# A change to a kernel

A Trainium2 kernel in raw Bass. Each change is traced through the code before it is run; then its result is given, and at the end why.

## The inputs

From the reference program:

~~~python
D_MODEL = 1024
BATCH = 1
SEQ = 2048
DEPTH = 1
DEC_BATCH = 8
DEC_SEQ = 1
PAST_LEN = 2048
PAGE_SIZE = 128
N_HEADS = 8
QK_NOPE = 128
QK_ROPE = 64
V_DIM = 128
Q_RANK = 256
KV_RANK = 128
ATT_WIDTH = N_HEADS * V_DIM
SOFTMAX_SCALE = (QK_NOPE + QK_ROPE) ** -0.5
ROPE_BASE = 10000.0
Q_BLOCK = 128
NEG_INF = -1e30
POOL_WINDOWS = (2, 4, 8, 16)
N_POOL_GROUPS = 4
POOL_GROUP_DIM = 128
POOL_WIDTH = N_POOL_GROUPS * POOL_GROUP_DIM
POOL_HIST = 15
EPS = 1e-6
OFF_KV = Q_RANK
OFF_KR = OFF_KV + KV_RANK
OFF_ZA = OFF_KR + QK_ROPE
OFF_UP = OFF_ZA + ATT_WIDTH
OFF_ZP = OFF_UP + POOL_WIDTH
OFF_GA = OFF_ZP + POOL_WIDTH
OFF_GP = OFF_GA + D_MODEL
IN_COLS = OFF_GP + D_MODEL
SPLIT_POINTS = (OFF_KV, OFF_KR, OFF_ZA, OFF_UP, OFF_ZP, OFF_GA, OFF_GP)
kernel_name = "mla_pool_gated_hybrid_step"
_drawn_inputs = setup_inputs
def setup_inputs(seed: int = 0) -> dict:
    key = jax.random.key(seed)
    ks = jax.random.split(key, 24)
    n_pages = PAST_LEN // PAGE_SIZE
    n_used = DEC_BATCH * n_pages
    n_phys = n_used + n_used // 4
    def nrm(k, shape, scale):
        return jax.random.normal(k, shape, dtype=jnp.float32) * scale
    def gain(k, shape):
        return 1.0 + 0.05 * jax.random.normal(k, shape, dtype=jnp.float32)
    page_table = jax.random.permutation(ks[0], n_phys)[:n_used].reshape(DEC_BATCH, n_pages).astype(jnp.int32)
    return {
        "x_prompt": nrm(ks[1], (BATCH, SEQ, D_MODEL), 1.0),
        "x_sample": nrm(ks[2], (DEC_BATCH, DEC_SEQ, D_MODEL), 1.0),
        "cache_ckv": nrm(ks[3], (DEPTH, n_phys, PAGE_SIZE, KV_RANK), 1.0),
        "cache_krope": nrm(ks[4], (DEPTH, n_phys, PAGE_SIZE, QK_ROPE), 1.0),
        "state_pool": nrm(ks[5], (DEPTH, DEC_BATCH, POOL_HIST, POOL_WIDTH), 1.0),
        "page_table": page_table,
        "g_pre": gain(ks[6], (DEPTH, D_MODEL)),
        "w_in": nrm(ks[7], (DEPTH, D_MODEL, IN_COLS), D_MODEL ** -0.5),
        "g_q": gain(ks[8], (DEPTH, Q_RANK)),
        "w_uq": nrm(ks[9], (DEPTH, Q_RANK, N_HEADS * (QK_NOPE + QK_ROPE)), Q_RANK ** -0.5),
        "g_kv": gain(ks[10], (DEPTH, KV_RANK)),
        "w_uk": nrm(ks[11], (DEPTH, KV_RANK, N_HEADS, QK_NOPE), KV_RANK ** -0.5),
        "w_uv": nrm(ks[12], (DEPTH, KV_RANK, N_HEADS, V_DIM), KV_RANK ** -0.5),
        "w_o_att": nrm(ks[13], (DEPTH, ATT_WIDTH, D_MODEL), ATT_WIDTH ** -0.5),
        "w_pool": nrm(ks[14], (DEPTH, N_POOL_GROUPS, POOL_GROUP_DIM, POOL_GROUP_DIM), POOL_GROUP_DIM ** -0.5),
        "pool_scale": gain(ks[15], (DEPTH, POOL_WIDTH)),
        "w_o_pool": nrm(ks[16], (DEPTH, POOL_WIDTH, D_MODEL), POOL_WIDTH ** -0.5),
        "w_out": nrm(ks[17], (DEPTH, D_MODEL, D_MODEL), D_MODEL ** -0.5),
        "g_final": gain(ks[18], (D_MODEL,)),
    }
def setup_inputs(seed=0):
    import zlib
    import numpy as np
    out = dict(_drawn_inputs(seed))
    spreads = {}
    factors = {'cache_ckv': 5.279, 'cache_krope': 8.0, 'g_q': 8.0, 'pool_scale': 4.223}
    for name, (base, spread) in spreads.items():
        noise = np.random.default_rng([zlib.crc32(name.encode()), seed]).standard_normal(out[name].shape)
        drawn = base * np.exp(spread * noise) if base else spread * noise
        out[name] = __import__('jax').numpy.asarray(drawn.astype(out[name].dtype))
    for name, factor in factors.items():
        out[name] = (out[name] * factor).astype(out[name].dtype)
    return out
~~~

## The kernel

This version passes the check below. Parts that the changes do not touch are left out, as marked.

~~~python
from contextlib import ExitStack
import numpy as np
import concourse.bass as bass
from concourse import mybir
f32 = mybir.dt.float32
f32r = mybir.dt.float32r
i32 = mybir.dt.int32
ALU = mybir.AluOpType
ACT = mybir.ActivationFunctionType
AX = mybir.AxisListType
P = 128
D = 1024
KD = D // P
SEQ = 2048
NDEC = 8
NH = 8
NOPE = 128
ROPE = 64
R = 128
QR = 256
KQ = QR // P
PAST = 2048
PAGE = 128
NPAGES = PAST // PAGE
NPHYS = NDEC * NPAGES + NDEC * NPAGES // 4
NG = 4
# ... lines 27 to 29 left out
SCALE = float((NOPE + ROPE) ** -0.5)
NEG = -1e30
PT = SEQ // P
NT = PT + 1
ROWS = NT * P
LAT = QR + R + ROPE
ABS = NH * R
QROPE = NH * ROPE
# ... lines 38 to 47 stand in the diff
NC = -(-(SEQ + NDEC) // T)
TOK = NC * T
NSUB = -(-T // P)
BLOCKS = tuple(min(P, T - s * P) for s in range(NSUB))
WHOLE = T // P
REST = T - WHOLE * P
TAIL = 23
LAST = SEQ - (NC - 1) * T
def split(e, low, source, high):
    return e.tensor_tensor(low, source, high.bitcast(f32), ALU.subtract)
# ... lines 58 to 62 left out
    for sem, value in waits:
# ... lines 64 to 71 left out
    for sem, value in counts:
# ... lines 73 to 75 left out
def three_products(pe, out, stationary, moving, depth, first=True, last=True):
    for k in range(depth):
        for a, b in ((0, 0), (0, 1), (1, 0)):
            mm = pe.matmul(out, stationary(a, k), moving(b, k),
# ... lines 80 to 82 left out
def project(nc, io, keep):
    with ExitStack() as ctx:
        def sb(name, shape, dt=f32):
            return ctx.enter_context(nc.sbuf_tensor("a_" + name, shape, dt))
        def sem(name):
            return ctx.enter_context(nc.semaphore("a_" + name))
        ident, kt, kv = keep["ident"], keep["kt"], keep["kv"]
        ps = [ctx.enter_context(nc.psum_tensor(f"a_ps{n}", [P, 512], f32)) for n in range(8)]
# ... lines 91 to 98 left out
        half = sb("half", [P, 2])
# ... lines 100 to 118 left out
        stat = sb("stat", [P, 12])
# ... lines 120 to 134 left out
        q_ok, qabs_ok, qrot_ok = sem("q_ok"), sem("qabs_ok"), sem("qrot_ok")
# ... lines 136 to 140 left out
        def steps(e, step, columns=lambda: None, prepare=lambda: None):
# ... lines 142 to 230 left out
            def columns():
                act.wait_ge(wlat_in, 16)
                for half in range(2):
                    act.activation(wlat[:, 0, 4 * half:4 * half + 4, :], wlat_f[:, 4 * half:4 * half + 4, :],
                                   ACT.Copy).then_inc(wq_hi, 1)
# ... lines 236 to 283 left out
            def columns():
                for half in range(2):
                    dve.wait_ge(wq_hi, half + 1)
                    at = slice(4 * half, 4 * half + 4)
                    low = split(dve, wlat[:, 1, at, :], wlat_f[:, at, :], wlat[:, 0, at, :])
                low.then_inc(weights_ok, 1)
# ... lines 290 to 355 left out
        def _(pe):
            def prepare():
                pe.wait_ge(wq_in, 48)
                for k in range(KQ):
                    for a in range(2):
                        for hh in range(4):
                            head = 4 * a + hh
                            mm = pe.matmul(ps[4 + 2 * a + k][:, hh * R:hh * R + R], wuq_t[:, head, k * P:k * P + P],
# ... lines 364 to 366 left out
            def step(i, pre, new, mid, old):
                if mid:
# ... lines 369 to 373 left out
                    for k in range(4):
                        mm = pe.transpose(ps_norm[:, k * P:k * P + P], norm[:, k * P:k * P + P], ident[:, :])
                    mm.then_inc(nt_ok, 1)
                if old:
                    o = i - 3
                    for a in range(2):
                        wait(pe, qabs_ok, 2 * o + 2)
                        for hh in range(4):
                            c = (4 * a + hh) * R
                            mm = pe.transpose(ps_q[a][:, hh * P:hh * P + P], qabs[:, c:c + R], ident[:, :])
# ... lines 384 to 392 left out
                if old:
                    wait(pe, qrot_ok, o + 1)
                    for hh in range(NH // 2):
                        mm = pe.transpose(ps_q[2][:, hh * P:hh * P + P],
                                          qrot[:, 2 * hh:2 * hh + 2, :].rearrange("p h c -> p (h c)"), ident[:, :])
                    mm.then_inc(qt_ok, 1)
                if pre:
                    wait(pe, h_ok, i + 1)
                    wait(pe, hf_ok, 2 * i)
                    for k in range(KD):
                        mm = pe.transpose(ps_x[k // 4][:, k % 4 * P:k % 4 * P + P], h[:, k * P:k * P + P], ident[:, :])
# ... lines 404 to 417 left out
def attend_orders():
# ... lines 419 to 423 left out
    scores = [("S", u, h, c) for u in range(units) for h in range(HG) for c in range(chunks(u))]
# ... lines 425 to 488 left out
    done, orders = {}, {e: [] for e in queues}
    now = {e: 0.0 for e in queues}
    while any(q for e in queues for q in queues[e]):
        engine = min((e for e in queues if any(queues[e])), key=lambda e: now[e])
        ready, later = None, []
        for queue in queues[engine]:
            if queue:
# ... lines 496 to 498 left out
                at = max(times, default=-1.0) + 0.1
# ... lines 500 to 507 left out
        step = ready.pop(0)
# ... lines 509 to 512 left out
def attend(nc, io, keep, early):
    with ExitStack() as ctx:
        def sb(name, shape, dt=f32):
            return ctx.enter_context(nc.sbuf_tensor("b_" + name, shape, dt))
        def sem(name):
            return ctx.enter_context(nc.semaphore("b_" + name))
        ident, kt, kv, mask = keep["ident"], keep["kt"], keep["kv"], keep["mask"]
        ps = [ctx.enter_context(nc.psum_tensor(f"b_ps{n}", [P, 512], f32)) for n in range(8)]
        ps_s, ps_t, ps_o = ps[0:NS], ps[NS:NS + NTB], ps[6:8]
# ... lines 522 to 524 left out
        pt = [sb(f"pt{n}", [P, 2, HG * P], f32r) for n in range(NPT)]
        ol = [sb(f"ol{n}", [P, HG * P]) for n in range(2)]
        top = sb("top", [P, 2 * HG, 4])
        low = sb("low", [P, 2 * HG, 4])
        bias = sb("bias", [P, 2 * HG])
        total = sb("total", [P, 2 * HG, 2])
        both = sb("both", [P, 2 * HG])
        inverse = sb("inverse", [P, 2 * HG])
        q_in = [sem("q_in0"), sem("q_in1")]
        q_hi, q_half, q_ok = sem("q_hi"), sem("q_half"), sem("q_ok")
        s_ok, s_sb, bias_ok, exp_ok, inv_ok, p_ok = (
            sem("s_ok"), sem("s_sb"), sem("bias_ok"), sem("exp_ok"), sem("inv_ok"), sem("p_ok"))
# ... lines 537 to 546 stand in the diff
        for kind in "STVEP":
            for n, step in enumerate(x for order in orders.values() for x in order if x[0] == kind):
                number[step] = n
        parts = lambda u: -(-(u // NGRP + 1) // PART)
        tiles = lambda u: u // NGRP + 1
        chunks = lambda u: -(-tiles(u) // 4)
        last_turn = lambda u: number["T", u, tiles(u) - 1] + 1
# ... lines 554 to 556 left out
        def _(sp):
            def load_q(u):
                i, g = u // NGRP, u % NGRP
                if u >= 2:
                    sp.wait_ge(q_hi, 2 * (u - 1))
                    sp.wait_ge(q_ok, u - 1)
                at = 2 * HG
                sp.dma_start(qf[u % 2][:, 0, :, :], io["q"][i, :, HG * g:HG * g + HG, :]).then_inc(q_in[u % 2], 16)
                for half in range(2):
                    pairs = io["q"][i, ROPE * half:ROPE * half + ROPE, at + 2 * g:at + 2 * g + 2, :]
                    for copy in range(2):
                        sp.dma_start(qf[u % 2][ROPE * copy:ROPE * copy + ROPE, 1, half:HG:2, :],
                                     pairs).then_inc(q_in[u % 2], 16)
# ... lines 570 to 572 left out
            sp.dma_start(pages[:, :], io["pages"]).then_inc(pages_in, 16)
            sp.dma_start(run[:, :], io["page_part"]).then_inc(pages_in, 16)
            sp.wait_ge(q_zero, 1)
            sp.dma_start(q[:, 0, :, :], io["q"][NT - 1, :, 0:NH, 0:NDEC]).then_inc(dq_in, 16)
            for half in range(2):
                for copy in range(2):
                    sp.dma_start(q[ROPE * copy:ROPE * copy + ROPE, 1 + copy, half:NH:2, :],
                                 io["q"][NT - 1, ROPE * half:ROPE * half + ROPE, NH:NH + NH // 2, 0:NDEC]
                                 ).then_inc(dq_in, 16)
# ... lines 582 to 586 left out
        def _(pool):
            for u in range(units):
                pool.wait_ge(q_in[u % 2], 80 * (u // 2 + 1))
                pool.wait_ge(q_hi, 2 * (u + 1))
                if u >= 1:
                    pool.wait_ge(q_ok, u)
                split(pool, qs[u % 2][:, 1, :, :], qf[u % 2][:, 0, :, :], qs[u % 2][:, 0, :, :]).then_inc(q_half, 1)
                pool.wait_ge(q_half, u + 1)
                split(pool, qs[u % 2][ROPE:P, 2, :, :], qf[u % 2][ROPE:P, 1, :, :],
# ... lines 596 to 604 stand in the diff
                kind, u = step[:2]
                if kind == "Q":
                    act.wait_ge(q_in[u % 2], 80 * (u // 2 + 1))
                    if u >= 2:
                        act.wait_ge(s_ok, number["S", u - 2, HG - 1, chunks(u - 2) - 1] + 1)
# ... lines 610 to 619 stand in the diff
                    act.wait_ge(bias_ok, HG * u + h + 1)
                    act.activation(sp_[row][:, keys], sp_[row][:, keys], ACT.Exp, bias=bias[:, row:row + 1],
                                   scale=SCALE, accum_out=total[:, row, part:part + 1]).then_inc(exp_ok, 1)
                elif kind == "H":
                    n = number["T", u, step[2]]
                    act.wait_ge(t_ok, n + 1)
                    if n >= NPT:
                        act.wait_ge(v_ok, n - NPT + 1)
                    act.activation(pt[n % NPT][:, 0, :], ps_t[n % NTB][:, :], ACT.Copy).then_inc(pt_hi, 1)
                elif kind == "O":
# ... lines 630 to 633 left out
                    act.activation(ol[u % 2][:, :], ps_o[u % 2][:, :], ACT.Copy).then_inc(ol_ok, 1)
                    act.wait_ge(ol_ok, u + 1)
                    act.dma_start(io["olat"][:, HG * g:HG * g + HG, i * P:i * P + P],
                                  ol[u % 2][:, :].rearrange("p (h t) -> p h t", h=HG)).then_inc(o_out[u % 2], 16)
        @block.vector
        def _(dve):
            dve.wait_ge(pages_in, 32)
# ... lines 641 to 654 stand in the diff
                if kind == "C":
                    _, _, h, c = step
                    row = (u % 2) * HG + h
                    n = number["S", u, h, c]
                    keys = min(4, tiles(u) - 4 * c) * P
                    dve.wait_ge(s_ok, n + 1)
                    if u >= 2 and c == 0:
                        dve.wait_ge(t_ok, last_turn(u - 2))
                        dve.wait_ge(exp_ok, number["E", u - 2, h, parts(u - 2) - 1] + 1)
                    out, inp = sp_[row][:, 512 * c:512 * c + keys], ps_s[n % NS][:, 0:keys]
                    if c == chunks(u) - 1:
                        dve.tensor_tensor_reduce(out=out, in0=inp, in1=mask[:, 512 - keys:512], scale=1.0,
                                                 scalar=3 * NEG, op0=ALU.add, op1=ALU.max,
                                                 accum_out=top[:, row, c:c + 1]).then_inc(s_sb, 1)
                    else:
                        dve.tensor_scalar(out, inp, 1.0, None, ALU.mult, ALU.max,
                                          accum_out=top[:, row, c:c + 1]).then_inc(s_sb, 1)
                elif kind == "B":
                    h = step[2]
                    row = (u % 2) * HG + h
                    dve.wait_ge(s_sb, number["S", u, h, chunks(u) - 1] + 1)
                    dve.tensor_scalar(low[:, row, 0:chunks(u)], top[:, row, 0:chunks(u)], -SCALE, None, ALU.mult,
                                      ALU.min, accum_out=bias[:, row:row + 1]).then_inc(bias_ok, 1)
                elif kind == "I":
                    h = step[2]
                    row = (u % 2) * HG + h
                    dve.wait_ge(exp_ok, number["E", u, h, parts(u) - 1] + 1)
                    whole = total[:, row, 0:1]
                    if parts(u) == 2:
                        whole = both[:, row:row + 1]
                        dve.tensor_tensor(whole, total[:, row, 0:1], total[:, row, 1:2], ALU.add).then_inc(sum_ok, 1)
# ... lines 686 to 696 stand in the diff
                    dve.wait_ge(inv_ok, HG * u + h + 1)
                    dve.tensor_scalar(sp_[row][:, keys], sp_[row][:, keys], inverse[:, row:row + 1], None,
                                      ALU.mult).then_inc(p_ok, 1)
                elif kind == "L":
                    n = number["T", u, step[2]]
                    dve.wait_ge(pt_hi, n + 1)
                    split(dve, pt[n % NPT][:, 1, :], ps_t[n % NTB][:, :], pt[n % NPT][:, 0, :]).then_inc(pt_ok, 1)
        @block.tensor
        def _(pe):
            for step in orders["PE"]:
                u = step[1]
                if step[0] == "S":
                    _, _, h, c = step
                    n = number[step]
                    first, keys = 4 * c, min(4, tiles(u) - 4 * c)
                    if h == 0 and c == 0:
                        pe.wait_ge(q_ok, u + 1)
                    if n >= NS:
                        pe.wait_ge(s_sb, n - NS + 1)
                    q = qs[u % 2]
                    pairs = ((0, 0), (0, 2), (1, 0), (2, 1), (2, 3))
                    for k, (a, b) in enumerate(pairs):
                        mm = pe.matmul(ps_s[n % NS][:, 0:keys * P], q[:, a, h, :], kt[:, first:first + keys, b, :],
                                       start=k == 0, stop=k == len(pairs) - 1)
                    mm.then_inc(s_ok, 1)
                elif step[0] == "T":
                    j, n = step[2], number[step]
                    if j == 0:
                        pe.wait_ge(p_ok, number["P", u, HG - 1, parts(u) - 1] + 1)
                    if n >= NTB:
                        pe.wait_ge(pt_ok, n - NTB + 1)
                    for h in range(HG):
                        mm = pe.transpose(ps_t[n % NTB][:, h * P:h * P + P],
                                          sp_[(u % 2) * HG + h][:, j * P:j * P + P], ident[:, :])
                    mm.then_inc(t_ok, 1)
                elif step[0] == "V":
                    j, n = step[2], number[step]
                    pe.wait_ge(pt_ok, n + 1)
                    if j == 0 and u >= 2:
                        pe.wait_ge(ol_ok, u - 1)
                    for k, (a, b) in enumerate(((0, 0), (0, 1), (1, 0))):
                        mm = pe.matmul(ps_o[u % 2][:, :], kv[:, j, a, :], pt[n % NPT][:, b, :],
                                       start=j == 0 and k == 0, stop=j == tiles(u) - 1 and k == 2)
                    mm.then_inc(v_ok, 1)
def early_decode(nc, ctx):
# ... lines 742 to 762 stand in the diff
    with ExitStack() as ctx:
        def sb(name, shape, dt=f32):
            return ctx.enter_context(nc.sbuf_tensor("c_" + name, shape, dt))
        def sem(name):
# ... lines 767 to 915 stand in the diff
        for n in (2 * pair, 2 * pair + 1):
            order += [("GA", n), ("GP", n), ("OA", n)]
        order.append(("OP", 2 * pair))
    return order + [("WO", n) for n in range(KD)]
ORDER = weight_order()
NW = len(ORDER)
AT = {tile: k for k, tile in enumerate(ORDER)}
# ... lines 923 to 933 left out
def merge(nc, io):
    with ExitStack() as ctx:
        def sb(name, shape, dt=f32):
            return ctx.enter_context(nc.sbuf_tensor("d_" + name, shape, dt))
        def sem(name):
            return ctx.enter_context(nc.semaphore("d_" + name))
        bank = [ctx.enter_context(nc.psum_tensor(f"d_ps{n}", [P, 512], f32)) for n in range(8)]
# ... lines 941 to 962 left out
        ident = sb("ident", [P, P])
# ... lines 964 to 973 left out
        half = sb("half", [P, 1])
# ... lines 975 to 1019 left out
        def _(sp):
# ... lines 1021 to 1082 left out
            for s, rows in enumerate(BLOCKS):
                sp.wait_ge(y_ok, 4 * NC + s + 1)
                at = NC * T + s * P
# ... lines 1086 to 1235 left out
        def _(dve):
# ... lines 1237 to 1265 left out
            for c in range(NC):
# ... lines 1267 to 1273 left out
                for k, (kind, n) in enumerate(ORDER):
# ... lines 1275 to 1333 left out
                    if k in FINAL:
                        s = FINAL.index(k)
                        wait_all(dve, const_in, CONSTS, (rinv_ok, c * 4 + s + 1))
                        dve.scalar_tensor_tensor(y[0:BLOCKS[s], s, :], y[0:BLOCKS[s], s, :], fstat[0:BLOCKS[s], s, 2:3],
                                                 gfin[0:BLOCKS[s], :], ALU.mult, ALU.mult).then_inc(y_ok, 1)
                add_output(KD - 2)
                add_output(KD - 1)
            for s in range(4):
                dve.wait_ge(rinv_ok, NC * 4 + s + 1)
                dve.scalar_tensor_tensor(y[0:BLOCKS[s], s, :], y[0:BLOCKS[s], s, :], fstat[0:BLOCKS[s], s, 2:3],
                                         gfin[0:BLOCKS[s], :], ALU.mult, ALU.mult).then_inc(y_ok, 1)
        @block.tensor
        def _(pe):
            def turn_output(c, n):
# ... lines 1348 to 1350 left out
                for s, rows in enumerate(BLOCKS):
                    mm = pe.transpose(bank[xt_bank(n)][0:rows, s * P:s * P + P], yt[n % 2][:, s * P:s * P + rows],
                                      ident[:, :])
                mm.then_inc(xt_ok, 1)
            for c in range(NC):
                for k, (kind, n) in enumerate(ORDER):
# ... lines 1357 to 1378 left out
                    if kind == "OP":
                        for a in range(2):
                            mm = three_products(pe, bank[6 + a][:, 0:T], lambda part, j: w[:, part, NG * a + j, :],
                                                lambda part, j: gpl[:, part, j, :], NG)
                    else:
# ... lines 1384 to 1390 left out
                        mm = three_products(pe, bank[out_bank(kind, n)][:, 0:T],
                                            lambda part, j: w[:, part, done + j, :],
                                            lambda part, j: moving[:, part, done + j, :], KD - done, first=done == 0)
                    mm.then_inc(tile_ok, 1)
# ... lines 1395 to 1402 left out
def finish(outs):
    y = outs["y"][T:]
    tail = outs["u_tail"].transpose(2, 1, 0).reshape(TAIL, NG * P)
    state = np.concatenate([outs["hist_out"], tail[HIST:, None, :]], axis=1)
# ... lines 1407 to 1409 left out
def build(nc, io):
    with ExitStack() as ctx:
        def sb(name, shape, dt=f32):
            return ctx.enter_context(nc.sbuf_tensor(name, shape, dt))
        keep = {
            "ident": sb("ident", [P, P]),
            "mask": sb("mask", [P, 512]),
# ... lines 1417 to 1422 stand in the diff
        decode(nc, io, keep, early)
    merge(nc, io)
INPUTS = ("x", "w_lat", "w_uq_t", "w_uk_t", "w_uq_rope", "g_pre", "g_kv", "g_q", "cos", "sin", "mask", "ident",
          "w", "w_uv", "w_pool", "pool_scale", "head", "hist", "hist_t", "pick", "g_final",
          "pages", "page_part", "own", "cache_ckv", "cache_krope")
OUTPUTS = {"ckv": (ROWS, R), "krope": (ROWS, ROPE), "y": ((NC + 1) * T, D), "u_tail": (P, NG, TAIL),
           "hist_out": (NDEC, HIST - 1, NG * P)}
SCRATCH = {"olat": (P, NH, TOK), "ht": (P, KD, ROWS), "q": (NT, P, NH + NH // 2, P)}
def laid_out(x_prompt, x_sample, cache_ckv, cache_krope, state_pool, page_table, g_pre, w_in, g_q, w_uq,
             g_kv, w_uk, w_uv, w_o_att, w_pool, pool_scale, w_o_pool, w_out, g_final):
    c = np.ascontiguousarray
    w_in, w_uq, w_uk, w_uv = w_in[0], w_uq[0].reshape(QR, NH, NOPE + ROPE), w_uk[0], w_uv[0]
    x = np.zeros((ROWS, D), np.float32)
    x[:SEQ] = x_prompt[0]
    x[SEQ:SEQ + NDEC] = x_sample[:, 0]
    inv = (10000.0 ** (-np.arange(ROPE // 2) / (ROPE // 2))).astype(np.float32)
    pos = np.minimum(np.arange(ROWS), PAST).astype(np.float32)
    angle = np.tile(pos[:, None] * inv[None, :], (1, 2))
    by_tile = lambda a: c(a.reshape(NT, P, ROPE).transpose(1, 0, 2))
    mask = np.zeros((P, 512), np.float32)
    mask[:, 384:][np.arange(P)[None, :] > np.arange(P)[:, None]] = NEG
    rows = lambda a, k: c(a.reshape(k, P, -1).transpose(1, 0, 2))
# ... lines 1445 to 1449 left out
               "GP": w_in[:, ga + D:], "OA": w_o_att[0], "WO": w_out[0]}
    w = np.empty((NW, P, KD, P), np.float32)
    for k, (kind, n) in enumerate(ORDER):
        if kind == "OP":
            for a in range(2):
                w[k, :, NG * a:NG * a + NG] = rows(w_o_pool[0][:, (n + a) * P:(n + a + 1) * P], NG)
        else:
# ... lines 1457 to 1465 stand in the diff
        "x": x,
        "w_lat": rows(w_in[:, :LAT], KD),
        "w_uq_t": c(w_uq[:, :, :NOPE].transpose(2, 1, 0)),
        "w_uk_t": c(w_uk.transpose(2, 1, 0)),
        "w_uq_rope": rows(w_uq[:, :, NOPE:].reshape(QR, QROPE), KQ),
        "g_pre": c(g_pre[0]), "g_kv": c(g_kv[0]),
        "g_q": c(g_q[0].reshape(KQ, P).T),
        "cos": by_tile(np.cos(angle)), "sin": by_tile(np.sin(angle)),
        "mask": mask, "ident": np.eye(P, dtype=np.float32),
        "w": w.reshape(NW, P, KD * P),
        "w_uv": c(w_uv.reshape(R, NG, 2 * P)),
        "w_pool": c(w_pool[0].transpose(1, 0, 2)),
        "pool_scale": c(pool_scale[0].reshape(NG, P).T),
        "head": c(head), "pick": pick,
        "hist": c(state_pool[0]),
        "hist_t": c(state_pool[0].reshape(NDEC, HIST, NG, P).transpose(3, 2, 0, 1).reshape(P, NG, NDEC * HIST)),
# ... lines 1482 to 1493 left out
    io = {name: nc.dram_tensor("in_" + name, arrays[name].shape, mybir.dt.from_np(arrays[name].dtype),
                               kind="ExternalInput").ap() for name in INPUTS}
# ... lines 1496 to 1503 left out
~~~

## The check

Each version is built for the chip and then run in the instruction-level simulator with its race detector on. The run must end, and the outputs must be finite and agree with the reference within bounds. A version can fail by a data race, a semaphore race, a deadlock, NaN or inf, wrong values, a read of memory that it has not written, or a refusal by the build. The simulator fills memory that was never written with NaN and refuses most reads of bytes that still belong to an earlier tile.

## Change 1, to the kernel above

~~~diff
--- before.py
+++ after.py
@@ -38,10 +38,10 @@
 QCOLS = QROPE + ABS
 NS, NTB, NPT = 3, 3, 4
 PART = 8
-SH = NDEC * NH
-SROW = SH + NH
 RUN = PAST // P
-EARLY = 2
+QUAD = 4
+PAD = P // QUAD
+EARLY_N, EARLY_R = 4, 3
 HG = 4
 NGRP = NH // HG
 T = 412
@@ -537,10 +537,9 @@
         sum_ok, mask_in = sem("sum_ok"), sem("mask_in")
         t_ok, pt_hi, pt_ok, v_ok, ol_ok = sem("t_ok"), sem("pt_hi"), sem("pt_ok"), sem("v_ok"), sem("ol_ok")
         o_out = [sem("o_out0"), sem("o_out1")]
-        pages, run, rows, q, qc_f, qp_f, qc, qp = (
-            early[name] for name in ("pages", "run", "rows", "q", "qc_f", "qp_f", "qc", "qp"))
-        pages_in, rows_ok, dq_in, q_zero, qc_f_ok, qp_f_ok, dq_hi, dq_ok = (
-            early[name] for name in ("pages_in", "rows_ok", "q_in", "q_zero", "qc_f_ok", "qp_f_ok", "q_hi", "q_ok"))
+        pages, run, rows, q, qd = (early[name] for name in ("pages", "run", "rows", "q", "qd"))
+        pages_in, rows_ok, dq_in, q_zero, dq_ok = (
+            early[name] for name in ("pages_in", "rows_ok", "q_in", "q_zero", "q_ok"))
         orders = attend_orders()
         units = PT * NGRP
         number = {}
@@ -596,9 +595,10 @@
                       qs[u % 2][ROPE:P, 2, :, :]).then_inc(q_ok, 1)
             pool.wait_ge(q_ok, units)
             pool.wait_ge(rows_ok, 1)
-            for sequence in range(EARLY):
-                fetch_cache(pool, io, rows, sequence, early["cn"][sequence], early["rn"][sequence],
-                            early["cache_in"][sequence])
+            for sequence in range(EARLY_N):
+                fetch_latents(pool, io, rows, sequence, early["cn"][sequence], early["cache_in"][sequence])
+                if sequence < EARLY_R:
+                    fetch_rotary(pool, io, rows, sequence, early["rn"][sequence], early["cache_in"][sequence])
         @block.scalar
         def _(act):
             for step in orders["ACT"]:
@@ -610,10 +610,6 @@
                     act.activation(qs[u % 2][:, 0, :, :], qf[u % 2][:, 0, :, :], ACT.Copy).then_inc(q_hi, 1)
                     act.activation(qs[u % 2][:, 2, :, :], qf[u % 2][:, 1, :, :], ACT.Copy).then_inc(q_hi, 1)
                 elif kind == "E":
-                    if step == ("E", 0, 0, 0):
-                        act.wait_ge(qp_f_ok, 1)
-                        act.activation(qp[:, 0, :, :], qp_f[:, :, :], ACT.Copy).then_inc(dq_hi, 1)
-                        act.activation(qc[:, 0, :, :], qc_f[:, :, :], ACT.Copy).then_inc(dq_hi, 1)
                     _, _, h, part = step
                     row = (u % 2) * HG + h
                     keys = slice(part * PART * P, min(tiles(u), (part + 1) * PART) * P)
@@ -641,14 +637,10 @@
             dve.scalar_tensor_tensor(rows[:, :], pages[:, :], PAGE // RUN, run[:, :], ALU.mult,
                                      ALU.add).then_inc(rows_ok, 1)
             dve.memset(q[:, :, :, :], 0.0).then_inc(q_zero, 1)
-            dve.memset(qp_f[:, :, :], 0.0).then_inc(q_zero, 1)
+            dve.memset(qd[:, :, :, :], 0.0).then_inc(q_zero, 1)
             dve.wait_ge(dq_in, 80)
-            dve.tensor_copy(qc_f[:, :, :].rearrange("p a (s h) -> p a s h", s=NDEC),
-                            q[:, :, :, :].rearrange("p a h s -> p a s h")).then_inc(qc_f_ok, 1)
-            dve.wait_ge(qc_f_ok, 1)
             dve.wait_ge(q_zero, 2)
-            dve.tensor_copy(qp_f[:, :, :].rearrange("p a (s c) -> p a s c", s=NDEC)[:, :, :, 0:NH],
-                            qc_f[:, :, :].rearrange("p a (s h) -> p a s h", s=NDEC)).then_inc(qp_f_ok, 1)
+            dve.tensor_copy(qd[:, :, :, 0:NH], q[:, :, :, :].rearrange("p a h s -> p a s h")).then_inc(dq_ok, 1)
             dve.wait_ge(mask_in, 16)
             for step in orders["DVE"]:
                 kind, u = step[:2]
@@ -686,11 +678,6 @@
                         dve.wait_ge(sum_ok, HG * (u - PART * NGRP) + h + 1)
                     dve.reciprocal(inverse[:, row:row + 1], whole).then_inc(inv_ok, 1)
                 elif kind == "P":
-                    if step == ("P", 0, 0, 0):
-                        dve.wait_ge(qp_f_ok, 1)
-                        dve.wait_ge(dq_hi, 2)
-                        split(dve, qp[:, 1, :, :], qp_f[:, :, :], qp[:, 0, :, :]).then_inc(dq_ok, 1)
-                        split(dve, qc[:, 1, :, :], qc_f[:, :, :], qc[:, 0, :, :]).then_inc(dq_ok, 1)
                     _, _, h, part = step
                     row = (u % 2) * HG + h
                     keys = slice(part * PART * P, min(tiles(u), (part + 1) * PART) * P)
@@ -742,21 +729,20 @@
     def sb(name, shape, dt=f32):
         return ctx.enter_context(nc.sbuf_tensor("e_" + name, shape, dt))
     early = {name: ctx.enter_context(nc.semaphore("e_" + name))
-             for name in ("pages_in", "rows_ok", "q_in", "q_zero", "qc_f_ok", "qp_f_ok", "q_hi", "q_ok")}
+             for name in ("pages_in", "rows_ok", "q_in", "q_zero", "q_ok")}
     early["cache_in"] = [ctx.enter_context(nc.semaphore(f"e_cache_in{s}")) for s in range(NDEC)]
     for name in ("pages", "run", "rows"):
         early[name] = sb(name, [P, NDEC], i32)
-    early["cn"] = [sb(f"cn{s}", [P, RUN, R]) for s in range(EARLY)]
-    early["rn"] = [sb(f"rn{s}", [P, RUN, ROPE]) for s in range(EARLY)]
+    early["cn"] = [sb(f"cn{s}", [P, RUN, R]) for s in range(EARLY_N)]
+    early["rn"] = [sb(f"rn{s}", [P, RUN, ROPE]) for s in range(EARLY_R)]
     early["q"] = sb("q", [P, 3, NH, NDEC])
-    early["qc_f"] = sb("qc_f", [P, 3, SH])
-    early["qp_f"] = sb("qp_f", [P, 3, NDEC * SROW])
-    early["qc"] = sb("qc", [P, 2, 3, SH], f32r)
-    early["qp"] = sb("qp", [P, 2, 3, NDEC * SROW], f32r)
+    early["qd"] = sb("qd", [P, 3, NDEC, PAD])
     return early
-def fetch_cache(pool, io, rows, sequence, cn, rn, cache_in):
+def fetch_latents(pool, io, rows, sequence, cn, cache_in):
     at = bass.IndirectOffsetOnAxis(ap=rows[:, sequence:sequence + 1], axis=0)
     pool.indirect_dma_start(cn[:, :, :].rearrange("p t r -> p (t r)"), None, io["cache_ckv"], at).then_inc(cache_in, 16)
+def fetch_rotary(pool, io, rows, sequence, rn, cache_in):
+    at = bass.IndirectOffsetOnAxis(ap=rows[:, sequence:sequence + 1], axis=0)
     pool.indirect_dma_start(rn[:, :, :].rearrange("p t r -> p (t r)"), None, io["cache_krope"],
                             at).then_inc(cache_in, 16)
 def decode(nc, io, keep, early):
@@ -767,149 +753,212 @@
             return ctx.enter_context(nc.semaphore("c_" + name))
         ident, kt = keep["ident"], keep["kt"]
         bank = [ctx.enter_context(nc.psum_tensor(f"c_ps{n}", [P, 512], f32)) for n in range(8)]
-        ps_c, ps_r, ps_s, ps_new, ps_o = bank[0:2], bank[2:4], bank[4:8], bank[2], bank[3]
-        PARTS = ((0, 0), (0, 1), (1, 0))
-        STEPS = NDEC * 4
-        rows, qc, qp, cache_in, q_ok = (early[name] for name in ("rows", "qc", "qp", "cache_in", "q_ok"))
-        cn = early["cn"] + [sb(f"cn{s}", [P, RUN, R]) for s in range(EARLY, NDEC)]
-        rn = early["rn"] + [sb(f"rn{s}", [P, RUN, ROPE]) for s in range(EARLY, NDEC)]
+        ps_s, ps_c, ps_r, ps_new = bank[0:2], bank[2:5], bank[5:7], bank[7]
+        ps_pn, ps_o, ps_ot = bank[6], (bank[7], bank[0]), bank[1]
+        NCT, NRT = len(ps_c), len(ps_r)
+        GROUPS, CHUNKS = NDEC // QUAD, RUN // 4
+        STEPS = GROUPS * CHUNKS
+        rows, qd, cache_in, q_ok = (early[name] for name in ("rows", "qd", "cache_in", "q_ok"))
+        cn = early["cn"] + [sb(f"cn{s}", [P, RUN, R]) for s in range(EARLY_N, NDEC)]
+        rn = early["rn"] + [sb(f"rn{s}", [P, RUN, ROPE]) for s in range(EARLY_R, NDEC)]
+        ckeys = nc.alloc_sbuf_tensor_at("c_ckeys", [P, 2, QUAD, 512], f32, offset=keep["kv_at"])
+        rkeys = sb("rkeys", [P, 2, QUAD, 2 * P])
         cnew = sb("cnew", [NDEC, R])
-        ckeys = [sb(f"ckeys{n}", [P, 2, 4, P], f32r) for n in range(2)]
-        rkeys = [sb(f"rkeys{n}", [P, 2, 2, P], f32r) for n in range(2)]
-        own = sb("own", [SH, NDEC])
-        sc = sb("sc", [SH, PAST + NDEC])
-        pt = sb("pt", [P, RUN, SH])
-        ptn = sb("ptn", [NDEC, SH])
-        o = sb("o", [NH, NDEC, R])
-        top = sb("top", [SH, 5])
-        low = sb("low", [SH, 5])
-        stat = sb("stat", [SH, 3])
-        bias, total, inverse = stat[:, 0:1], stat[:, 1:2], stat[:, 2:3]
+        own = sb("own", [P, GROUPS, NDEC])
+        sc = [sb(f"sc{g}", [P, PAST + NDEC]) for g in range(GROUPS)]
+        pt = [sb(f"pt{g}", [P, RUN, P]) for g in range(GROUPS)]
+        ptn = sb("ptn", [NDEC, GROUPS, P])
+        o = sb("o", [P, GROUPS, R])
+        top = sb("top", [P, GROUPS, CHUNKS + 1])
+        low = sb("low", [P, GROUPS, CHUNKS + 1])
+        bias, total, inverse = sb("bias", [P, GROUPS]), sb("total", [P, GROUPS]), sb("inverse", [P, GROUPS])
         olat = sb("olat", [P, NH, TOK - SEQ])
         new_in = sem("new_in")
-        turned, keys_hi, keys_ok, s_ok, new_ok = (
-            sem("turned"), sem("keys_hi"), sem("keys_ok"), sem("s_ok"), sem("new_ok"))
-        s_sb, bias_ok, exp_ok, inv_ok, p_ok = sem("s_sb"), sem("bias_ok"), sem("exp_ok"), sem("inv_ok"), sem("p_ok")
-        o_sb, o_turned = sem("o_sb"), sem("o_turned")
-        pt_turned, pt_ok, o_ok, olat_ok, olat_out = (
-            sem("pt_turned"), sem("pt_ok"), sem("o_ok"), sem("olat_ok"), sem("olat_out"))
+        turned_c, turned_r, ckeys_ok, rkeys_ok, s_ok, s_sb = (
+            sem("turned_c"), sem("turned_r"), sem("ckeys_ok"), sem("rkeys_ok"), sem("s_ok"), sem("s_sb"))
+        new_ok, new_sb, bias_ok, exp_ok, inv_ok = (
+            sem("new_ok"), sem("new_sb"), sem("bias_ok"), sem("exp_ok"), sem("inv_ok"))
+        p_turned, pt_ok, o_ok, o_sb, o_turned, olat_ok, olat_out = (
+            sem("p_turned"), sem("pt_ok"), sem("o_ok"), sem("o_sb"), sem("o_turned"), sem("olat_ok"), sem("olat_out"))
+        ps_p = lambda g, n: bank[2 + n]
         block = ctx.enter_context(nc.Block())
         @block.sync
         def _(sp):
-            sp.dma_start(own[:, :], io["own"]).then_inc(new_in, 16)
+            sp.dma_start(own[:, :, :], io["own"]).then_inc(new_in, 16)
             sp.dma_start(cnew[:, :], io["ckv"][SEQ:SEQ + NDEC, :]).then_inc(new_in, 16)
-            sp.wait_ge(olat_ok, 2)
+            sp.wait_ge(olat_ok, 1 + GROUPS)
             sp.dma_start(io["olat"][:, :, SEQ:TOK], olat[:, :, :]).then_inc(olat_out, 16)
             sp.wait_ge(olat_out, 16)
         @block.gpsimd
         def _(pool):
-            for sequence in range(EARLY, NDEC):
-                fetch_cache(pool, io, rows, sequence, cn[sequence], rn[sequence], cache_in[sequence])
+            for sequence in range(EARLY_R, NDEC):
+                fetch_rotary(pool, io, rows, sequence, rn[sequence], cache_in[sequence])
+                if sequence >= EARLY_N:
+                    fetch_latents(pool, io, rows, sequence, cn[sequence], cache_in[sequence])
         @block.scalar
         def _(act):
-            for n in range(STEPS):
-                act.wait_ge(turned, n + 1)
+            def keys(n, j):
+                at = n * QUAD + j
+                act.wait_ge(turned_c, at + 1)
                 if n >= 2:
                     act.wait_ge(s_ok, n - 1)
-                act.activation(ckeys[n % 2][:, 0, :, :], ps_c[n % 2][:, :], ACT.Copy).then_inc(keys_hi, 1)
-                act.activation(rkeys[n % 2][:, 0, :, :], ps_r[n % 2][:, 0:2 * P], ACT.Copy).then_inc(keys_hi, 1)
-            act.wait_ge(bias_ok, 1)
-            act.activation(sc[:, :], sc[:, :], ACT.Exp, bias=bias, scale=SCALE, accum_out=total).then_inc(exp_ok, 1)
-            act.wait_ge(pt_turned, 1)
-            act.activation(pt[:, 0:RUN // 2, :], bank[0][:, :], ACT.Copy).then_inc(pt_ok, 1)
-            act.wait_ge(pt_turned, 3)
-            act.activation(ptn[:, :], ps_new[0:NDEC, 0:SH], ACT.Copy).then_inc(pt_ok, 1)
-            for n in range(2):
-                act.wait_ge(o_ok, n + 1)
-                act.activation(o[:, 4 * n:4 * n + 4, :], ps_s[n][0:NH, :], ACT.Copy).then_inc(o_sb, 1)
-            act.wait_ge(o_turned, 1)
-            act.activation(olat[:, :, 0:NDEC].rearrange("p h s -> p s h"),
-                           ps_o[:, 0:SH].rearrange("p (s h) -> p s h", s=NDEC), ACT.Copy).then_inc(olat_ok, 1)
+                act.activation(ckeys[:, n % 2, j, :], ps_c[at % NCT][:, :], ACT.Copy).then_inc(ckeys_ok, 1)
+            def exponents(g):
+                act.wait_ge(bias_ok, g + 1)
+                act.activation(sc[g][:, :], sc[g][:, :], ACT.Exp, bias=bias[:, g:g + 1], scale=SCALE,
+                               accum_out=total[:, g:g + 1]).then_inc(exp_ok, 1)
+            def turned_exponents(g):
+                for n in (0, 1):
+                    act.wait_ge(p_turned, 5 * g + n + 1)
+                    act.activation(pt[g][:, 4 * n:4 * n + 4, :], ps_p(g, n)[:, :], ACT.Copy).then_inc(pt_ok, 1)
+            for n in range(STEPS):
+                for j in range(QUAD):
+                    keys(n, j)
+                    if n == CHUNKS and j == QUAD - 1:
+                        exponents(0)
+            turned_exponents(0)
+            exponents(1)
+            turned_exponents(1)
+            act.wait_ge(o_ok, GROUPS)
+            act.wait_ge(inv_ok, GROUPS)
+            act.activation(o[:, 1, :], ps_o[1][:, 0:R], ACT.Copy, scale=inverse[:, 1:2]).then_inc(o_sb, 1)
         @block.vector
         def _(dve):
             dve.memset(olat[:, :, NDEC:TOK - SEQ], 0.0).then_inc(olat_ok, 1)
+            def keys(n, j):
+                at = n * QUAD + j
+                dve.wait_ge(turned_r, at + 1)
+                if n >= 2:
+                    dve.wait_ge(s_ok, n - 1)
+                dve.tensor_copy(rkeys[:, n % 2, j, :], ps_r[at % NRT][:, 0:2 * P]).then_inc(rkeys_ok, 1)
+            def scores(n):
+                g, c = n // CHUNKS, n % CHUNKS
+                dve.wait_ge(s_ok, n + 1)
+                dve.tensor_scalar(sc[g][:, 512 * c:512 * c + 512], ps_s[n % 2][:, :], 1.0, None, ALU.mult, ALU.max,
+                                  accum_out=top[:, g, c:c + 1]).then_inc(s_sb, 1)
+            def new_scores(g):
+                dve.wait_ge(new_in, 32)
+                dve.wait_ge(new_ok, g + 1)
+                dve.tensor_tensor_reduce(out=sc[g][:, PAST:PAST + NDEC], in0=ps_new[:, NDEC * g:NDEC * g + NDEC],
+                                         in1=own[:, g, :], scale=1.0, scalar=3 * NEG, op0=ALU.add, op1=ALU.max,
+                                         accum_out=top[:, g, CHUNKS:CHUNKS + 1]).then_inc(new_sb, 1)
+            def maximum(g):
+                dve.wait_ge(s_sb, CHUNKS * g + CHUNKS)
+                dve.wait_ge(new_sb, g + 1)
+                dve.tensor_scalar(low[:, g, :], top[:, g, :], -SCALE, None, ALU.mult, ALU.min,
+                                  accum_out=bias[:, g:g + 1]).then_inc(bias_ok, 1)
+            def turned_exponents(g):
+                for n in (2, 3):
+                    dve.wait_ge(p_turned, 5 * g + n + 1)
+                    dve.tensor_copy(pt[g][:, 4 * n:4 * n + 4, :], ps_p(g, n)[:, :]).then_inc(pt_ok, 1)
+                dve.wait_ge(p_turned, 5 * g + 5)
+                dve.tensor_copy(ptn[:, g, :], ps_pn[0:NDEC, 0:P]).then_inc(pt_ok, 1)
+                dve.wait_ge(exp_ok, g + 1)
+                dve.reciprocal(inverse[:, g:g + 1], total[:, g:g + 1]).then_inc(inv_ok, 1)
+            def latents(g):
+                dve.wait_ge(o_turned, g + 1)
+                dve.tensor_copy(olat[:, :, QUAD * g:QUAD * g + QUAD],
+                                ps_ot[:, 0:P].rearrange("p (s h) -> p h s", s=QUAD)[:, 0:NH, :]).then_inc(olat_ok, 1)
             for n in range(STEPS):
-                dve.wait_ge(keys_hi, 2 * n + 1)
-                split(dve, ckeys[n % 2][:, 1, :, :], ps_c[n % 2][:, :], ckeys[n % 2][:, 0, :, :])
-                dve.wait_ge(keys_hi, 2 * n + 2)
-                split(dve, rkeys[n % 2][:, 1, :, :], ps_r[n % 2][:, 0:2 * P], rkeys[n % 2][:, 0, :, :]).then_inc(keys_ok, 1)
-            dve.wait_ge(new_in, 32)
-            dve.wait_ge(new_ok, 1)
-            dve.tensor_tensor_reduce(out=sc[:, PAST:PAST + NDEC], in0=ps_new[0:SH, 0:NDEC], in1=own[:, :], scale=1.0,
-                                     scalar=3 * NEG, op0=ALU.add, op1=ALU.max, accum_out=top[:, 4:5])
-            for c in range(4):
-                dve.wait_ge(s_ok, STEPS - 3 + c)
-                dve.tensor_scalar(sc[:, 512 * c:512 * c + 512], ps_s[c][0:SH, :], 1.0, None, ALU.mult, ALU.max,
-                                  accum_out=top[:, c:c + 1]).then_inc(s_sb, 1)
-            dve.wait_ge(s_sb, 4)
-            dve.tensor_scalar(low[:, :], top[:, :], -SCALE, None, ALU.mult, ALU.min, accum_out=bias).then_inc(bias_ok, 1)
-            dve.wait_ge(exp_ok, 1)
-            dve.reciprocal(inverse, total).then_inc(inv_ok, 1)
+                for j in range(QUAD):
+                    if n >= 1 and j == 1:
+                        scores(n - 1)
+                        if n == 1:
+                            new_scores(0)
+                            new_scores(1)
+                        if n == CHUNKS:
+                            maximum(0)
+                    keys(n, j)
+            scores(STEPS - 1)
+            maximum(1)
+            turned_exponents(0)
+            dve.wait_ge(o_ok, 1)
             dve.wait_ge(inv_ok, 1)
-            dve.tensor_scalar(sc[:, :], sc[:, :], inverse, None, ALU.mult).then_inc(p_ok, 1)
-            dve.wait_ge(pt_turned, 2)
-            dve.tensor_scalar(pt[:, RUN // 2:RUN, :], bank[1][:, :], 1.0, None, ALU.mult).then_inc(pt_ok, 1)
+            dve.tensor_scalar(o[:, 0, :], ps_o[0][:, 0:R], inverse[:, 0:1], None, ALU.mult).then_inc(o_sb, 1)
+            turned_exponents(1)
+            latents(0)
+            latents(1)
         @block.tensor
         def _(pe):
-            def scores(n):
-                s, c = n // 4, n % 4
-                at = slice(s * SH, s * SH + SH)
-                pe.wait_ge(keys_ok, n + 1)
-                for k, (a, b) in enumerate(PARTS):
-                    pe.matmul(ps_s[c][0:SH, :], qp[:, a, 0, at], ckeys[n % 2][:, b, :, :],
-                              start=s == 0 and k == 0, stop=False)
-                for half in range(2):
-                    for k, (a, b) in enumerate(PARTS):
-                        mm = pe.matmul(ps_s[c][0:SH, :].rearrange("q (t a k) -> q t a k", t=2, a=2)[:, :, half, :],
-                                       qp[:, a, 1 + half, at], rkeys[n % 2][:, b, :, :], start=False,
-                                       stop=s == NDEC - 1 and half == 1 and k == 2)
-                mm.then_inc(s_ok, 1)
-            for n in range(STEPS):
-                s, c = n // 4, n % 4
+            def transposes(n, j):
+                g, c = n // CHUNKS, n % CHUNKS
+                s, at = QUAD * g + j, QUAD * n + j
                 if c == 0:
                     pe.wait_ge(cache_in[s], 32)
+                if at >= NCT:
+                    pe.wait_ge(ckeys_ok, at - NCT + 1)
+                for t in range(4):
+                    mm = pe.transpose(ps_c[at % NCT][:, t * P:t * P + P], cn[s][:, 4 * c + t, :], ident[:, :])
+                mm.then_inc(turned_c, 1)
+                if at >= NRT:
+                    pe.wait_ge(rkeys_ok, at - NRT + 1)
+                for t in range(2):
+                    first = 4 * c + 2 * t
+                    mm = pe.transpose(ps_r[at % NRT][:, t * P:t * P + P],
+                                      rn[s][:, first:first + 2, :].rearrange("p t r -> p (t r)"), ident[:, :])
+                mm.then_inc(turned_r, 1)
+            def columns(g):
+                return [(QUAD * g + j, j, slice(PAD * j, PAD * j + PAD)) for j in range(QUAD)]
+            def scores(n):
+                g = n // CHUNKS
+                pe.wait_ge(ckeys_ok, QUAD * n + QUAD)
+                pe.wait_ge(rkeys_ok, QUAD * n + QUAD)
                 if n >= 2:
-                    pe.wait_ge(keys_ok, n - 1)
-                for j in range(4):
-                    pe.transpose(ps_c[n % 2][:, j * P:j * P + P], cn[s][:, 4 * c + j, :], ident[:, :])
-                for j in range(2):
-                    at = 4 * c + 2 * j
-                    mm = pe.transpose(ps_r[n % 2][:, j * P:j * P + P],
-                                      rn[s][:, at:at + 2, :].rearrange("p t r -> p (t r)"), ident[:, :])
-                mm.then_inc(turned, 1)
-                if n == 1:
-                    pe.wait_ge(q_ok, 2)
-                if n >= 1:
-                    scores(n - 1)
+                    pe.wait_ge(s_sb, n - 1)
+                for s, j, to in columns(g):
+                    pe.matmul(ps_s[n % 2][to, :], qd[:, 0, s, :], ckeys[:, n % 2, j, :], start=True, stop=False)
+                for half in range(2):
+                    for s, j, to in columns(g):
+                        mm = pe.matmul(ps_s[n % 2][to, :].rearrange("q (t a k) -> q t a k", t=2, a=2)[:, :, half, :],
+                                       qd[:, 1 + half, s, :],
+                                       rkeys[:, n % 2, j, :].rearrange("p (t k) -> p t k", t=2),
+                                       start=False, stop=half == 1)
+                mm.then_inc(s_ok, 1)
+            def new_scores(g):
+                out = slice(NDEC * g, NDEC * g + NDEC)
+                for k, (part, b) in enumerate(((0, 0), (0, 2), (1, 1), (1, 3))):
+                    for s, j, to in columns(g):
+                        mm = pe.matmul(ps_new[to, out], qd[:, part, s, :], kt[:, NT - 1, b, 0:NDEC].bitcast(f32),
+                                       start=k == 0, stop=k == 3)
+                mm.then_inc(new_ok, 1)
+            def turn_exponents(g):
+                pe.wait_ge(exp_ok, g + 1)
+                for n in range(4):
+                    for t in range(4):
+                        at = (4 * n + t) * P
+                        mm = pe.transpose(ps_p(g, n)[:, t * P:t * P + P], sc[g][:, at:at + P], ident[:, :])
+                    mm.then_inc(p_turned, 1)
+                pe.transpose(ps_pn[0:NDEC, 0:P], sc[g][:, PAST:PAST + NDEC], ident[:, :]).then_inc(p_turned, 1)
+            def values(g):
+                pe.wait_ge(pt_ok, 5 * g + 5)
+                pe.wait_ge(new_in, 32)
+                for s, j, to in columns(g):
+                    pe.matmul(ps_o[g][to, 0:R], ptn[:, g, to], cnew[:, :], start=True, stop=False)
+                for t in range(RUN):
+                    for s, j, to in columns(g):
+                        mm = pe.matmul(ps_o[g][to, 0:R], pt[g][:, t, to], cn[s][:, t, :], start=False, stop=t == RUN - 1)
+                mm.then_inc(o_ok, 1)
+            def turn_latents(g):
+                pe.wait_ge(o_sb, g + 1)
+                if g == 1:
+                    pe.wait_ge(olat_ok, 2)
+                pe.transpose(ps_ot[:, 0:P], o[:, g, :], ident[:, :]).then_inc(o_turned, 1)
+            pe.wait_ge(q_ok, 1)
+            for n in range(STEPS):
+                for j in range(QUAD):
+                    transposes(n, j)
+                    if n >= 1 and j == 0:
+                        scores(n - 1)
+                if n == 0:
+                    new_scores(0)
+                    new_scores(1)
             scores(STEPS - 1)
-            pe.wait_ge(keys_ok, STEPS)
-            for k, (a, b) in enumerate(PARTS):
-                pe.matmul(ps_new[0:SH, 0:NDEC], qc[:, a, 0, :], kt[:, NT - 1, 2 * b, 0:NDEC], start=k == 0, stop=False)
-            for k, (a, b) in enumerate(PARTS):
-                mm = pe.matmul(ps_new[0:SH, 0:NDEC], qc[:, a, 1, :], kt[:, NT - 1, 2 * b + 1, 0:NDEC],
-                               start=False, stop=k == 2)
-            mm.then_inc(new_ok, 1)
-            pe.wait_ge(p_ok, 1)
-            for part_ in range(2):
-                for j in range(RUN // 2):
-                    at = (part_ * RUN // 2 + j) * P
-                    mm = pe.transpose(bank[part_][:, j * SH:j * SH + SH], sc[:, at:at + P], ident[0:SH, 0:SH])
-                mm.then_inc(pt_turned, 1)
-            pe.transpose(ps_new[0:NDEC, 0:SH], sc[:, PAST:PAST + NDEC], ident[0:SH, 0:SH]).then_inc(pt_turned, 1)
-            pe.wait_ge(pt_ok, 3)
-            pe.wait_ge(new_in, 32)
-            for s in range(NDEC):
-                at = slice(s * NH, s * NH + NH)
-                out = ps_s[s // 4][0:NH, s % 4 * R:s % 4 * R + R]
-                pe.matmul(out, ptn[:, at], cnew[:, :], start=True, stop=False)
-                for j in range(RUN):
-                    mm = pe.matmul(out, pt[:, j, at], cn[s][:, j, :], start=False, stop=j == RUN - 1)
-                if s % 4 == 3:
-                    mm.then_inc(o_ok, 1)
-            pe.wait_ge(o_sb, 2)
-            for s in range(NDEC):
-                mm = pe.transpose(ps_o[:, s * NH:s * NH + NH], o[:, s, :], ident[0:NH, 0:NH])
-            mm.then_inc(o_turned, 1)
+            turn_exponents(0)
+            values(0)
+            turn_exponents(1)
+            turn_latents(0)
+            values(1)
+            turn_latents(1)
 def weight_order():
     order = [("U", g) for g in range(NG)] + [("ZP", g) for g in range(NG)] + [("ZA", h) for h in range(NH)]
     for pair in range(KD // 2):
@@ -1417,6 +1466,7 @@
             "kt": sb("kt", [P, NT, 4, P], f32r),
             "kv": sb("kv", [P, NT, 2, R], f32r),
         }
+        keep["kv_at"] = nc.sbuf_base - NT * 2 * R * 4
         project(nc, io, keep)
         early = early_decode(nc, ctx)
         attend(nc, io, keep, early)
@@ -1457,9 +1507,9 @@
             w[k] = rows(sources[kind][:, n * P:n * P + P], KD)
     count = np.minimum(np.array(WINDOWS)[:, None], np.arange(HIST)[None, :] + 1)
     head = np.broadcast_to((np.array(WINDOWS)[:, None] / count).astype(np.float32), (P, NG, HIST))
-    own = np.full((NDEC, NH, NDEC), NEG, np.float32)
+    own = np.full((NDEC, PAD, NDEC), NEG, np.float32)
     own[np.arange(NDEC), :, np.arange(NDEC)] = 0
-    own = own.reshape(NDEC * NH, NDEC)
+    own = c(own.reshape(NDEC // QUAD, P, NDEC).transpose(1, 0, 2))
     pick = np.zeros((NC, P, 2, NDEC), np.float32)
     pick[NC - 1, :, 0], pick[:NC - 1, :, 1] = 1, 1
     return {
~~~

### Trace

1. Hunks in order.
   - Constants: `SH`, `SROW`, `EARLY` go; `QUAD = 4`, `PAD = 32`, `EARLY_N, EARLY_R = 4, 3` come.
   - `attend` names: of the early query names `q`, `q_in`, `q_zero` and `q_ok` remain, and `qd` comes.
   - Attend Pool: four latent and three rotary fetches.
   - Attend ACT: the `qp`/`qc` copies go. Attend DVE: `qd` memset and copy replace four buffers; the splits go.
   - `early_decode`: new sizes, and the fetch is divided in two.
   - `decode`: new banks, `ckeys` placed over `kv`, two groups of four sequences at partitions 32j, and new semaphores throughout.
   - `build`: `kv_at`. `laid_out`: `own` becomes [128, 2, 8].

2. Query path in attend. Does `qd` hold finite data everywhere? `dve.memset(qd...)` raises `q_zero` to 2, and the copy follows `wait_ge(q_zero, 2)` and `wait_ge(dq_in, 80)`. SP issues 1 + 4 DMAs on that semaphore, 80 in all. Output `qd[:, :, :, 0:NH]` is [P,3,8,8], and `p a s h` gives the same. Columns 8 to 31 stay zero. The copy raises `dq_ok` once, and decode's PE waits `q_ok` for 1. The removed splits raised `dq_ok` and the removed ACT copies raised `dq_hi`; every printed wait on `dq_hi`, `qc_f_ok` and `qp_f_ok` went with them.

3. Fetches. `cache_in[s]` must reach 32. Sequences 0–2 get both DMAs in attend. Sequence 3 gets latents there and rotary in decode, since `range(EARLY_R, NDEC)` starts at 3 and `sequence >= EARLY_N` is false for it. Sequences 4–7 get both in decode. Each semaphore receives exactly 32, and 32 is the full count, as the Trainium skill's DMA page requires.

4. Space in attend. `keep`: 512 + 2048 + 34816 + 17408 = 54784 B. Early: 96 + 32768 + 12288 + 768 + 3072 = 48992 B, against 48480 before. Lines 522–524 are left out, so `qf`, `qs` and `sp_` follow from their uses: 8192 + 12288 + 65536. With `pt` 16384, `ol` 4096 and the small ones 416, that is 106912. The total is 210688, under about 208 KiB (the SBUF page's usable figure) by about 2,100 B. Tight but inside.

5. Space in decode. The remaining `cn` 32768, `rn` 20480, `rkeys` 8192, `sc` 16448, `pt` 16384, `ptn` and `o` 2048, `cnew` 512, `olat` 8·12·4 = 384, own 64, small 104: 97384. With `keep` and early this is 201160 B, so it fits.

6. Does `ckeys` overwrite something live? It is 2·4·512·4 = 16384 B at `nc.sbuf_base - NT * 2 * R * 4`, which is 17408 below the base. The line runs directly after `kv`, the last entry of `keep`, so the range lies inside `kv` if `sbuf_base` is the allocation top. Of the tensors in `keep`, decode takes only `ident, kt`, and `kv`'s last readers are attend's PE matmuls, in an earlier block. The meaning of `sbuf_base` and `alloc_sbuf_tensor_at` is not printed.

7. Key loop, n = 0. PE transposes at = 0,1,2 fill banks 2,3,4 and alternate banks 5,6. At at = 3, `ckeys_ok >= 1` frees bank 2; at at = 2, `rkeys_ok >= 1` frees bank 5. `new_scores(0)` and `(1)` then write bank 7. Can DVE read bank 7 for group 0 while PE writes group 1? `new_ok >= 1` alone would permit it. However, DVE calls `scores(0)` first, waiting `s_ok >= 1`, which comes from a PE matmul after both `new_scores`. The TensorE page states that MATMULs complete in program order, so the read is clear of the write.

8. Middle trip, n = 4. PE does `transposes(4,0)` (at 16: `ckeys_ok >= 14`, `rkeys_ok >= 15`), then `scores(3)` with `ckeys_ok >= 16` and `s_sb >= 2`. DVE does keys(4,0), scores(3), maximum(0) (`s_sb >= 4`, `new_sb >= 1`), then keys(4,1). `transposes(4,2)` needs `rkeys_ok >= 17`, met by keys(4,0). `transposes(4,3)` needs 18, met by keys(4,1) after DVE's scores(3), whose PE part is already issued. ACT runs `exponents(0)` after at = 19; `bias_ok` needs nothing newer from ACT. No cycle. Slot reuse in `ckeys`/`rkeys`: keys(n) waits `s_ok >= n - 1`, the completion of scores(n - 2), the slot's last reader.

9. Matmul shapes. Stationary `qd[:, a, s, :]` is 128 × 32 and the output is partitions 32j to 32j+31, 512 columns, one bank. The skill allows starts 0/32/64/96. `start=True` clears bits only in that bank × quadrant, so four interleaved groups are independent. Rotary accumulates on columns already set by the content matmul. `new_scores(1)` clears bits in bank 7, but group 0 is finished and its data stays. `kt[...].bitcast(f32)` matches the fp32 `qd`; pairs (0,0),(0,2),(1,1),(1,3) give q times high plus low, as the old `2*b` and `2*b+1` did.

10. Meaning of columns. `q` part 1 lies on partitions 0–63 and part 2 on 64–127; transposed `rn` pairs place even runs in 0–63 and odd in 64–127. View `(t a k)` at a = half lands on run 2t + half, agreeing with `first = 4c + 2t`. Row 32j + h of group g is sequence 4g + j, and `own` reshaped from (8,32,8) to (2,128,8) agrees. Padding rows score 0 with own key 0, so their total is finite and positive.

11. Tail. After scores(7), PE has seen `ckeys_ok` and `rkeys_ok` at 32, so banks 2–6 are free for `turn_exponents(0)`. ACT reads 2,3; DVE reads 4,5,6: five increments of `pt_ok`. Could group 1 increments meet the wait for 5? They need `p_turned >= 6`, issued after `values(0)`, which waited for 5. Overwriting banks 2–6 is covered by the same wait.

12. `values(0)` writes bank 7, last read by DVE before its `pt_ok` increments. `values(1)` writes bank 0, last read in scores(6), earlier still. Could ACT's `o_sb` satisfy PE's wait for 1? It needs `o_ok >= 2`, from `values(1)`, after `turn_latents(0)`. DVE's increment is therefore first.

13. `inverse` reads: DVE waits `inv_ok >= 1`; ACT waits for 2, and a [P,1] scale is a legal operand. `ps_ot` in bank 1 is rewritten only after `olat_ok >= 2` (memset plus latents(0)). SP waits for 3, the total. `(s h) -> p h s` with h = 32, cut to 8, is [P,8,4], equal to the `olat` slice; columns 8–11 are memset.

14. Precision. Scores and values use fp32 operands throughout; scaling by `inverse` after the values product is algebraically the same as before it.

15. Forecast: a pass. The riskiest new access is `ckeys` over `kv`, closed by `keep["kv_at"] = nc.sbuf_base - NT * 2 * R * 4` directly after `kv` is allocated, given the plain meaning of that base. Next is the bank 7 read, closed by `dve.wait_ge(s_ok, n + 1)` in `scores(0)`. The residue is builder behaviour around the placed tensor and the margin of about 2,100 B.

Verdict before the run: it passes the check (chance of passing: 80 in 100).

### Result

The version passed the check. It also gave the right result on a Trainium2 chip.

## Why change 1 passed

A near version failed with a data race:

~~~text
PsumBankConflict: PSUM bank conflict (core 0): DVE READ(c_ps7) and the earlier PE WRITE(c_ps7) both use PSUM bank 7, partitions 0-31, and nothing orders them: the earlier instruction is PE instruction #5064 and engine DVE is only synchronized with PE instructions through #5047.
Prior Instruction I-10772 :  PE Matmult out=[dt.float32@c_ps7_set+384:[[512, 8], [1, 128]]] in=[dt.float32@ident_set:[[128, 128], [1, 128]], dt.float32@c_sc1_set+2048:[[2056, 128], [1, 8]]] start_tensor_calc=True stop_tensor_calc=True is_transpose=True tile_size=(128, 32) tile_position=(0, 0)  update:S[c_p_turned]++1
[cut]
~~~

From that version to this one (the hunks that bear on the fault; 5 others are left out):

~~~diff
--- before.py
+++ after.py
@@ -754,5 +754,6 @@
         ident, kt = keep["ident"], keep["kt"]
         bank = [ctx.enter_context(nc.psum_tensor(f"c_ps{n}", [P, 512], f32)) for n in range(8)]
-        ps_s, ps_c, ps_r, ps_o = bank[0:2], bank[2:5], bank[5:7], bank[7]
+        ps_s, ps_c, ps_r, ps_new = bank[0:2], bank[2:5], bank[5:7], bank[7]
+        ps_pn, ps_o, ps_ot = bank[6], (bank[7], bank[0]), bank[1]
         NCT, NRT = len(ps_c), len(ps_r)
         GROUPS, CHUNKS = NDEC // QUAD, RUN // 4
@@ -852,5 +853,5 @@
                     dve.tensor_copy(pt[g][:, 4 * n:4 * n + 4, :], ps_p(g, n)[:, :]).then_inc(pt_ok, 1)
                 dve.wait_ge(p_turned, 5 * g + 5)
-                dve.tensor_copy(ptn[:, g, :], ps_o[0:NDEC, 384:512]).then_inc(pt_ok, 1)
+                dve.tensor_copy(ptn[:, g, :], ps_pn[0:NDEC, 0:P]).then_inc(pt_ok, 1)
                 dve.wait_ge(exp_ok, g + 1)
                 dve.reciprocal(inverse[:, g:g + 1], total[:, g:g + 1]).then_inc(inv_ok, 1)
@@ -874,5 +875,5 @@
             dve.wait_ge(o_ok, 1)
             dve.wait_ge(inv_ok, 1)
-            dve.tensor_scalar(o[:, 0, :], ps_o[:, 0:R], inverse[:, 0:1], None, ALU.mult).then_inc(o_sb, 1)
+            dve.tensor_scalar(o[:, 0, :], ps_o[0][:, 0:R], inverse[:, 0:1], None, ALU.mult).then_inc(o_sb, 1)
             turned_exponents(1)
             latents(0)
@@ -928,15 +929,13 @@
                         mm = pe.transpose(ps_p(g, n)[:, t * P:t * P + P], sc[g][:, at:at + P], ident[:, :])
                     mm.then_inc(p_turned, 1)
-                pe.transpose(ps_o[0:NDEC, 384:512], sc[g][:, PAST:PAST + NDEC], ident[:, :]).then_inc(p_turned, 1)
+                pe.transpose(ps_pn[0:NDEC, 0:P], sc[g][:, PAST:PAST + NDEC], ident[:, :]).then_inc(p_turned, 1)
             def values(g):
                 pe.wait_ge(pt_ok, 5 * g + 5)
                 pe.wait_ge(new_in, 32)
-                if g == 1:
-                    pe.wait_ge(o_sb, 1)
                 for s, j, to in columns(g):
-                    pe.matmul(ps_o[to, 0:R], ptn[:, g, to], cnew[:, :], start=True, stop=False)
+                    pe.matmul(ps_o[g][to, 0:R], ptn[:, g, to], cnew[:, :], start=True, stop=False)
                 for t in range(RUN):
                     for s, j, to in columns(g):
-                        mm = pe.matmul(ps_o[to, 0:R], pt[g][:, t, to], cn[s][:, t, :], start=False, stop=t == RUN - 1)
+                        mm = pe.matmul(ps_o[g][to, 0:R], pt[g][:, t, to], cn[s][:, t, :], start=False, stop=t == RUN - 1)
                 mm.then_inc(o_ok, 1)
             def turn_latents(g):
~~~

The place most easily broken is bank 7 after `values(0)`. Of PE, DVE waits only for `dve.wait_ge(o_ok, 1)`, then reads `ps_o[0][:, 0:R]`, while PE runs straight on into `turn_exponents(1)`. No wait in `turn_exponents(1)` keeps PE behind that read; the first that does is `pe.wait_ge(o_sb, g + 1)` in `turn_latents(0)`.

The near version sent the last transpose there to `ps_o[0:NDEC, 384:512]`, in bank 7. PE #5047 plus sixteen `sc` transposes and this one gives #5064, the instruction in the message. The message as printed cuts the DVE instruction, but the count fixes it: #5047 is then the last matmul of `values(0)`, which raises `o_ok`, and the one DVE read of bank 7 between that wait and the next wait on `p_turned` is the `tensor_scalar` into `o[:, 0, :]`. The columns differ (0–127 against 384–511), but bank and partitions 0–31 coincide. The deciding rule, in the message and the Trainium skill's PSUM page, is that ordering is owed per bank and quadrant, not per address.

Here `ps_pn, ps_o, ps_ot = bank[6], (bank[7], bank[0]), bank[1]` keeps PE off bank 7 after `values(0)`. Bank 6's group 0 reader raised `pt_ok`, and `values(0)` waited for 5. Bank 1's last score reader (`scores(7)`) and bank 0's (`scores(6)`) precede those increments on DVE. The second write of bank 1 waits `olat_ok` for 2. The `o_sb` wait in `values(1)` could go because `turn_latents(0)`, which PE runs before it, already waits `o_sb` for 1.

The trace in hindsight. The forecast was right. Steps 11 and 12 came nearest to deciding it: `pt_ok` at 5 covers banks 2–6 and the `values(0)` write of bank 7, and bank 0 is older. The coverage has a gap: DVE's read of bank 7 into `o[:, 0, :]` beside PE's `turn_exponents(1)` was never tested, and step 13 gave bank 1 only its rewrite, not its first write after `scores(7)`. Step 15 therefore ranked `ckeys` and the `new_scores` read above the real risk. Step 6 rested on the unprinted meaning of `sbuf_base` and `alloc_sbuf_tensor_at`, and step 4 on buffer sizes in left-out lines; the pass settles that the build accepts both, and the chip result that the outputs are right.

To carry over. When PSUM banks are reassigned, list for each bank every reader still running after its producer's increment, and check that the producing engine's next writes fall in another bank or quadrant, or wait for that reader, or are covered by a later increment of that engine that the reader waits for; disjoint columns in the same bank and quadrant are not enough.
